# A change to a kernel

A Trainium2 kernel in raw Bass. Each change is traced through the code before it is run; then its result is given, and at the end why.

## The inputs

From the reference program:

~~~python
D_MODEL = 1024
BATCH = 1
SEQ = 512
DEPTH = 1
N_MIXERS = 2
MEM_LEN = 256
D_FF = 2752
LN_EPS = 1e-5
ALPHA = (2 * DEPTH) ** 0.25
BETA_INIT = (8 * DEPTH) ** -0.25
GDN_HEADS = 6
GDN_DK = 128
GDN_DV = 128
GDN_W = GDN_HEADS * GDN_DV
GDN_CONV = 4
GDN_CHUNK = 64
DSA_HEADS = 12
DSA_DH = 64
DSA_W = DSA_HEADS * DSA_DH
DSA_KV_RANK = 256
IDX_HEADS = 8
IDX_DIM = 64
TOPK_MAX = 256
Q_BLOCK = 128
MEM_HEADS = 4
MEM_DH = 64
MEM_W = MEM_HEADS * MEM_DH
GDN_IN = 4 * GDN_W + 2 * GDN_HEADS + MEM_W
DSA_IN = DSA_W + DSA_KV_RANK + IDX_HEADS * IDX_DIM + IDX_DIM + IDX_HEADS + MEM_W
MIX_OUT = GDN_W + MEM_W
kernel_name = "hybrid_gdn_dsa_macaron_deepnorm"
~~~

The reference program's inputs, by name, type and shape:

~~~text
x: float32 [1, 512, 1024]
mem: float32 [1, 256, 1024]
l0_ffn1_w_in: float32 [1024, 5504]
l0_ffn1_w_out: float32 [2752, 1024]
l0_ln1_g: float32 [1024]
l0_ln1_b: float32 [1024]
l0_w_in: float32 [1024, 3340]
l0_conv_w: float32 [4, 2304]
l0_a_log: float32 [6]
l0_dt_bias: float32 [6]
l0_onorm_g: float32 [128]
l0_w_mem_kv: float32 [1024, 512]
l0_w_o: float32 [1024, 1024]
l0_ln2_g: float32 [1024]
l0_ln2_b: float32 [1024]
l0_ffn2_w_in: float32 [1024, 5504]
l0_ffn2_w_out: float32 [2752, 1024]
l0_ln3_g: float32 [1024]
l0_ln3_b: float32 [1024]
l1_ffn1_w_in: float32 [1024, 5504]
l1_ffn1_w_out: float32 [2752, 1024]
l1_ln1_g: float32 [1024]
l1_ln1_b: float32 [1024]
l1_w_in: float32 [1024, 1864]
l1_kv_norm_g: float32 [256]
l1_w_uk: float32 [12, 64, 256]
l1_w_uv: float32 [12, 256, 64]
l1_kidx_ln_g: float32 [64]
l1_kidx_ln_b: float32 [64]
l1_w_mem_kv: float32 [1024, 512]
l1_w_o: float32 [1024, 1024]
l1_ln2_g: float32 [1024]
l1_ln2_b: float32 [1024]
l1_ffn2_w_in: float32 [1024, 5504]
l1_ffn2_w_out: float32 [2752, 1024]
l1_ln3_g: float32 [1024]
l1_ln3_b: float32 [1024]
~~~

## The kernel

This version passes the check below. Parts that the changes do not touch are left out, as marked.

~~~python
from contextlib import ExitStack
import concourse.bass as bass
from concourse import mybir
P = 128
T = 512
D = 1024
F = 2752
KC = D // P
TC = T // P
FC = F // P
FR = F - FC * P
NB_IN = 2 * FC + 1
NB_OUT = FC + 1
RING = 4
ALPHA = 2.0 ** 0.25
LN_EPS = 1e-5
H = 6
G = 2
HG = H // G
TAPS = 4
LEVELS = 7
M = 256
MC = M // P
# ... lines 24 to 29 stand in the diff
ALU = mybir.AluOpType
ACT = mybir.ActivationFunctionType
# ... lines 32 to 40 stand in the diff
        def sb(name, shape, dt=F32):
            return ctx.enter_context(nc.sbuf_tensor(name, shape, dt))
        def sem(name):
            return ctx.enter_context(nc.semaphore(name))
        w_raw = sb("w_raw", [P, RING, D])
        w_hi = sb("w_hi", [P, RING, D], F32R)
        w_lo = sb("w_lo", [P, RING, D], F32R)
        xT_hi = sb("xT_hi", [P, KC, T], F32R)
        xT_lo = sb("xT_lo", [P, KC, T], F32R)
# ... lines 50 to 52 left out
        ident = sb("ident", [P, P])
# ... lines 54 to 62 left out
        shift = sb("shift", [P, TC])
        wba = sb("wba", [P, KC, NBA])
        wba_hi = sb("wba_hi", [P, KC, NBA], F32R)
        wba_lo = sb("wba_lo", [P, KC, NBA], F32R)
        conv_rows = sb("conv_rows", [TAPS * 3 * H, P])
        conv_w = sb("conv_w", [P, TAPS, 3 * H])
        onorm = sb("onorm", [P, 1])
# ... lines 70 to 76 stand in the diff
            return nc.alloc_sbuf_tensor_at(name, shape, dt, offset=zoff + offset)
        z = placed("z", 0, [P, TC, D])
        memT_hi = placed("memT_hi", 0, [P, KC, M], F32R)
        memT_lo = placed("memT_lo", 8192, [P, KC, M], F32R)
        HREG = 16384
        h = placed("h", HREG, [P, FC + 1, T])
        h_hi = placed("h_hi", HREG + 45056, [P, RING, T], F32R)
        h_lo = placed("h_lo", HREG + 53248, [P, RING, T], F32R)
        silu_g = placed("silu_g", HREG + 61440, [P, 2, T])
        chan = placed("chan", HREG, [P, NC, T])
        qm = placed("qm", HREG + 49152, [P, 2, T])
# ... lines 88 to 97 stand in the diff
        decay = group_buffers("decay", 0)
        amat = group_buffers("amat", 2 * UB)
        qk = group_buffers("qk", 4 * UB)
# ... lines 101 to 103 left out
        invT = group_buffers("invT", HREG + 57344)
# ... lines 105 to 111 left out
        ps = ctx.enter_context(nc.psum_tensor("ps", [P, 8, T], F32))
# ... lines 113 to 115 left out
        block_done = sem("block_done")
# ... lines 117 to 128 left out
        small_loaded = sem("small_loaded")
# ... lines 130 to 134 left out
        xT_hi_ready = sem("xT_hi_ready")
        xT_lo_ready = sem("xT_lo_ready")
        const_ready = sem("const_ready")
# ... lines 138 to 145 stand in the diff
        conv_step = sem("conv_step")
        conv_done = sem("conv_done")
        chan_ready = sem("chan_ready")
        gate_ready = sem("gate_ready")
# ... lines 150 to 156 stand in the diff
        probT_ready = sem("probT_ready")
        pv_done = sem("pv_done")
        cat_hi_ready = sem("cat_hi_ready")
        cat_lo_ready = sem("cat_lo_ready")
        col_vec = sem("col_vec")
# ... lines 162 to 164 left out
        gcol_ready = sem("gcol_ready")
# ... lines 166 to 196 left out
        def by_k(n, width=P):
            return w_raw[:, n % RING, :].rearrange("p (k c) -> p k c", k=KC)[:, :, 0:width]
# ... lines 199 to 202 left out
        def by_tokens(m):
            return ps[:, 2 * m:2 * m + 2, :].rearrange("p b (k t) -> p (b k) t", t=P)
        def col(j):
            return cols[:, j, :]
        def col_ht(j):
            return cols[:, j, :].rearrange("p (h t) -> p h t", h=H)
# ... lines 209 to 227 left out
        def _(sp):
            def load(n, dst, src, i=0):
                if n >= RING:
                    sp.wait_ge(hi_ready, n - RING + 1 + RING * i)
                    sp.wait_ge(lo_ready, n - RING + 1 + RING * i)
                sp.dma_start(dst, src).then_inc(raw_loaded[n % RING], 16)
            def load_x(m):
                sp.dma_start(z[:, m, :], a["x"][0, m * P:(m + 1) * P, :]).then_inc(x_loaded[m], 16)
            def ffn_loads(base, w_in, w_out):
# ... lines 237 to 261 left out
                with sp.Fori(0, FC // RING) as i:
                    for j in range(RING):
                        load(n + j, w_raw[:, (n + j) % RING, :], out_rows[:, bass.ds(i * RING + j, 1), :], i)
                for f in range(FC // RING * RING, FC):
                    load(n + f, w_raw[:, (n + f) % RING, :], out_rows[:, f, :])
# ... lines 267 to 280 stand in the diff
            ffn_loads(FFN2, a["l0_ffn2_w_in"], a["l0_ffn2_w_out"])
            for m in range(TC):
                sp.wait_ge(xtok_ready, 2 * TC + m + 1)
                sp.dma_start(out[0, m * P:(m + 1) * P, :], z[:, m, :]).then_inc(out_stored, 16)
            sp.wait_ge(out_stored, 16 * TC)
        @block.gpsimd
        def _(pool):
            made = [0]
            def step(ins):
                made[0] += 1
                ins.then_inc(const_ready, 1)
                pool.wait_ge(const_ready, made[0])
# ... lines 293 to 299 left out
            pool.dma_start(wba[:, :, :], a["l0_w_in"].rearrange("(k p) c -> p k c", p=P)[:, :, NC * P:NC * P + NBA])\
                .then_inc(small_loaded, 16)
            pool.dma_start(conv_rows[:, :], a["l0_conv_w"].rearrange("j (c p) -> (j c) p", p=P)).then_inc(small_loaded, 16)
            pool.dma_start(onorm[:, :], a["l0_onorm_g"].rearrange("(p o) -> p o", o=1)).then_inc(small_loaded, 16)
            pool.dma_start(a_log[:, :], a["l0_a_log"].partition_broadcast(P)).then_inc(small_loaded, 16)
            pool.dma_start(dt_bias[:, :], a["l0_dt_bias"].partition_broadcast(P)).then_inc(small_loaded, 16)
# ... lines 306 to 326 left out
            def scale_residual(L):
                for m in range(TC):
# ... lines 329 to 332 left out
                    pool.tensor_scalar(ax[:, m, :], z[:, m, :], ALPHA, 1.0, ALU.mult, ALU.mult).then_inc(ax_ready, 1)
            def add_bias(L):
                for m in range(TC):
                    pool.wait_ge(gained, TC * (L - 1) + m + 1)
                    pool.tensor_tensor(z[:, m, :], z[:, m, :], ln_b[:, :], ALU.add).then_inc(xtok_ready, 1)
            def load_gb(L, g, b):
                pool.wait_ge(xtok_ready, TC * L)
                pool.dma_start(ln_g[:, :], g.partition_broadcast(P)).then_inc(gb_loaded, 16)
                pool.dma_start(ln_b[:, :], b.partition_broadcast(P)).then_inc(gb_loaded, 16)
            scale_residual(0)
# ... lines 343 to 358 stand in the diff
                for g in range(G):
                    pool.wait_ge(decay_ready, nth(t, g))
                    pool.tensor_tensor(amat[g][:, :, :], decay[g][:, :, :], mask3(below[:, :]), ALU.mult)
                    if t:
                        pool.wait_ge(o_done, nth(t - 1, g))
                    pool.tensor_tensor(qk[g][:, :, :], decay[g][:, :, :], mask3(tri[:, :]), ALU.mult).then_inc(masks_ready, 1)
                    pool.wait_ge(egrow_ready, nth(t, g))
                    pool.tensor_tensor(qdec[g][:, :, :], qdec[g][:, :, :], group_tiles(NQ, g, t), ALU.mult).then_inc(qdec_ready, 1)
                for lev in range(LEVELS):
                    for g in range(G):
# ... lines 369 to 376 left out
                        pool.tensor_tensor(part[g][lev % 2][:, :, :], amat[g][:, :, :], mask3(level[:, lev, :]),
                                           ALU.mult).then_inc(part_ready, 1)
# ... lines 379 to 382 left out
        def _(act):
            def w_split_hi(n, i=0, rows=P):
                act.wait_ge(raw_loaded[n % RING], raw_count(n) + 16 * i)
                if n >= RING:
                    act.wait_ge(block_done, n - RING + 1 + RING * i)
                act.activation(w_hi[0:rows, n % RING, :], w_raw[0:rows, n % RING, :], ACT.Copy).then_inc(hi_ready, 1)
# ... lines 389 to 456 left out
            act.wait_ge(const_ready, 3)
            boundary(0, FFN1)
            act.wait_ge(small_loaded, 16 * 5)
            act.activation(wba_hi[:, :, :], wba[:, :, :], ACT.Copy).then_inc(ba_split, 1)
            ffn(FFN1, 0)
            boundary(1, MIX)
            def mem_hi(c):
                act.wait_ge(mem_psum, c + 1)
# ... lines 465 to 533 stand in the diff
                    act.wait_ge(grow_done, nth(t, g))
                    if t:
                        act.wait_ge(o_done, nth(t - 1, g))
                    for j in range(HG):
                        ins = act.activation(decay[g][:, j, :], bank3(g, 0)[:, j, :], ACT.Abs, bias=unit(NEGG, g * HG + j, t))
                    ins.then_inc(dist_ready, 1)
                    act.activation(qdec[g][:, :, :], bank3(g, 0), ACT.Exp).then_inc(egrow_ready, 1)
                    act.wait_ge(dist_ready, nth(t, g))
                    act.activation(decay[g][:, :, :], decay[g][:, :, :], ACT.Exp, scale=-1.0).then_inc(decay_ready, 1)
                for g in range(G):
                    act.wait_ge(kq_done, nth(t, g))
                    act.wait_ge(masks_ready, nth(t, g))
                    for j in range(HG):
                        ins = act.activation(decay[g][:, j, :], bank3(g, 3)[:, j, :], ACT.Copy, scale=unit(EDEC, g * HG + j, t))
                    ins.then_inc(kdec_ready, 1)
                    act.wait_ge(vT_done, nth(t, g))
                    for j in range(HG):
                        ins = act.activation(rhs[g][:, j, :], bank3(g, 0)[:, j, :], ACT.Copy, scale=unit(BR, g * HG + j, t))
                    ins.then_inc(vb_ready, 1)
                for lev in range(1, LEVELS):
                    for g in range(G):
                        act.wait_ge(quart_done, nth_level(t, g, lev, 1))
                        act.activation(quart[g][:, :, :], bank3(g, 1), ACT.Copy).then_inc(quart_ready, 1)
                for g in range(G):
                    act.wait_ge(u_done, nth(t, g))
                    act.activation(quart[g][:, :, :], bank3(g, 1), ACT.Copy).then_inc(u_ready, 1)
                for g in range(G):
# ... lines 561 to 566 stand in the diff
            column(col(RO), col(RO), ACT.Sqrt, 5)
            for hh in range(H):
                act.wait_ge(oT_ready, hh + 1)
                act.activation(xT_hi[:, hh, :], chan[:, NG + hh, :], ACT.Copy).then_inc(cat_hi_ready, 1)
            for k in range(RING, KC):
                w_split_hi(WO + k)
# ... lines 573 to 576 left out
        def _(dve):
            steps = [0]
            def then_next(ins):
                steps[0] += 1
                ins.then_inc(dve_step, 1)
                dve.wait_ge(dve_step, steps[0])
            def w_split_lo(n, i=0, rows=P):
                dve.wait_ge(hi_ready, n + 1 + RING * i)
                dve.tensor_tensor(w_lo[0:rows, n % RING, :], w_raw[0:rows, n % RING, :],
                                  w_hi[0:rows, n % RING, :].bitcast(F32), ALU.subtract).then_inc(lo_ready, 1)
            def transposed_lo(L, m):
                dve.wait_ge(xT_hi_ready, TC * L + m + 1)
                dve.tensor_tensor(xT_lo[:, :, m * P:(m + 1) * P], by_tokens(m),
                                  xT_hi[:, :, m * P:(m + 1) * P].bitcast(F32), ALU.subtract).then_inc(xT_lo_ready, 1)
            def ffn(base, hb):
                def gated(f, i=0, rows=P):
                    dve.wait_ge(silu_ready, hb + f + 1 + 2 * i)
                    if rows == P:
                        dve.wait_ge(block_done, base + 2 * f + 2 + RING * i)
# ... lines 596 to 630 left out
            def boundary(L, n0, factor=1.0):
# ... lines 632 to 646 left out
                def gain(m):
                    dve.wait_ge(normed, TC * (L - 1) + m + 1)
                    ins = dve.tensor_tensor(z[:, m, :], z[:, m, :], ln_g[:, :], ALU.mult)
# ... lines 650 to 678 left out
                w_split_lo(n0 + 2)
                w_split_lo(n0 + 3)
                transposed_lo(L, 3)
            boundary(0, FFN1)
            dve.wait_ge(ba_split, 1)
# ... lines 684 to 779 stand in the diff
                    dve.wait_ge(masks_ready, nth(t, g))
                    for j in range(HG):
                        ins = dve.scalar_tensor_tensor(amat[g][:, j, :], bank3(g, 1)[:, j, :], unit(BR2, g * HG + j, t),
                                                       amat[g][:, j, :], ALU.mult, ALU.mult)
                    ins.then_inc(a_ready, 1)
                    dve.tensor_tensor(qk[g][:, :, :], bank3(g, 2), qk[g][:, :, :], ALU.mult).then_inc(qk_ready, 1)
# ... lines 786 to 793 left out
                for lev in range(1, LEVELS):
                    for g in range(G):
                        dve.wait_ge(double_done, nth_level(t, g, lev, 1))
                        ins = dve.tensor_tensor(invT[g][:, :, :], invT[g][:, :, :], bank3(g, 2), ALU.subtract)
                        if lev < LEVELS - 1:
                            ins = dve.tensor_tensor(inv[g][:, :, :], inv[g][:, :, :], bank3(g, 3), ALU.subtract)
                        ins.then_inc(inv_ready, 1)
                if t:
                    for g in range(G):
                        dve.wait_ge(ks_done, nth(t - 1, g))
                        dve.wait_ge(vb_ready, nth(t, g))
                        for j in range(HG):
                            ins = dve.scalar_tensor_tensor(rhs[g][:, j, :], bank3(g, 0)[:, j, :], unit(NBG, g * HG + j, t),
                                                           rhs[g][:, j, :], ALU.mult, ALU.add)
                        ins.then_inc(rhs_ready, 1)
                if t < TC - 1:
                    for g in range(G):
                        dve.wait_ge(supd_done, nth(t, g))
                        dve.wait_ge(o_done, nth(t, g))
                        if t == 0:
                            ins = dve.tensor_copy(state[:, g * HG:(g + 1) * HG, :], bank3(g, 2))
                        else:
                            for j in range(HG):
                                ins = dve.scalar_tensor_tensor(state[:, g * HG + j, :], state[:, g * HG + j, :], unit(EGL, g * HG + j, t),
                                                               bank3(g, 2)[:, j, :], ALU.mult, ALU.add)
                        ins.then_inc(state_ready, 1)
            dve.wait_ge(o_ready, nth(TC - 1, G - 1))
            dve.scalar_tensor_tensor(col(RO), col(SS), 1.0 / P, col(EPSQ), ALU.mult, ALU.add).then_inc(col_vec, 1)
            dve.wait_ge(col_act, 9)
            then_next(dve.reciprocal(col(RO), col(RO)))
            for hh in range(H):
                for t in range(TC):
                    ins = dve.tensor_scalar(tile(NV + hh, t), tile(NV + hh, t), unit(RO, hh, t), None, ALU.mult)
                ins.then_inc(on_ready, 1)
            dve.wait_ge(gate_ready, H)
# ... lines 829 to 835 stand in the diff
                w_split_lo(WO + k)
            boundary(2, FFN2, 1.0)
            ffn(FFN2, FC + 1)
            boundary(3, None, 0.5)
        @block.tensor
        def _(pe):
# ... lines 842 to 845 left out
            def split_mms(dst, w, x, first=True, last=True):
                pe.matmul(dst, w[0], x[0], start=first, stop=False)
                pe.matmul(dst, w[0], x[1], start=False, stop=False)
                return pe.matmul(dst, w[1], x[0], start=False, stop=last)
# ... lines 850 to 852 left out
            def project(n, bank, i=0, part=None):
                block_ready(n, i)
                s = n % RING
                ts = slice(0, T) if part is None else slice(part * T // 2, (part + 1) * T // 2)
                for k in range(KC):
                    ks = slice(k * P, (k + 1) * P)
                    mm = split_mms(ps[:, bank, ts], (w_hi[:, s, ks], w_lo[:, s, ks]), (xT_hi[:, k, ts], xT_lo[:, k, ts]),
                                   k == 0, k == KC - 1)
                if part != 0:
                    mm.then_inc(block_done, 1)
# ... lines 863 to 907 left out
            def ffn(base, hb):
# ... lines 909 to 925 left out
                def out_block(f, i=0):
# ... lines 927 to 932 left out
                    mm.then_inc(block_done, 1)
# ... lines 934 to 947 left out
                    finish(nb + f0, m, blocks, lambda b: acts(f0 + b, P if f0 + b < FC else FR), FR)
                return fin
            pe.wait_ge(const_ready, 2)
# ... lines 951 to 965 stand in the diff
                else:
                    pe.wait_ge(memT_lo_ready, c)
                for k in range(KC):
                    mm = pe.transpose(by_tokens(3)[:, k, :], mem_tok[:, c, k * P:(k + 1) * P], ident[:, :])
                mm.then_inc(mem_psum, 1)
# ... lines 971 to 1004 stand in the diff
                                       (memT_hi[:, k, :], memT_lo[:, k, :]), k == 0, k == KC - 1)
                else:
                    for c in range(MC):
                        for k in range(KC):
                            ks, cs = slice(k * P, (k + 1) * P), slice(c * P, (c + 1) * P)
# ... lines 1010 to 1054 stand in the diff
                        pe.wait_ge(vb_ready, nth(0, g))
                    if t > 1:
                        pe.wait_ge(rhs_ready, nth(t - 2, g))
                    for j in range(HG):
                        mm = pe.matmul(bank3(g, 0)[:, j, :], unit(DEC, g * HG + j, t).to_broadcast([P, P]), tri[:, :],
                                       start=True, stop=True)
                    mm.then_inc(grow_done, 1)
                for g in range(G):
# ... lines 1063 to 1066 left out
                    for j in range(HG):
                        hh = g * HG + j
# ... lines 1069 to 1096 left out
                if t:
                    for g in range(G):
                        pe.wait_ge(vb_ready, nth(t, g))
                        for j in range(HG):
                            hh = g * HG + j
# ... lines 1102 to 1112 left out
                for g in range(G):
# ... lines 1114 to 1119 left out
                    for j in range(HG):
                        hh = g * HG + j
                        if t:
                            pe.matmul(bank3(g, 3)[:, j, :], qdec[g][:, j, :], state[:, hh, :], start=True, stop=False)
                        mm = pe.matmul(bank3(g, 3)[:, j, :], qk[g][:, j, :], quart[g][:, j, :], start=(t == 0), stop=True)
                    mm.then_inc(o_done, 1)
            pe.wait_ge(o_ready, nth(TC - 1, G - 1))
            for hh in range(H):
                pe.wait_ge(on_ready, hh + 1)
# ... lines 1129 to 1135 stand in the diff
                block_ready(WO + k)
                for m in range(TC):
                    mm = out_mms(WO + k, m, heads(k), k == 0, False)
                mm.then_inc(block_done, 1)
            boundary(2, lambda m, blocks: finish(WO + RING, m, blocks, lambda b: heads(RING + b)), FFN2)
# ... lines 1141 to 1159 left out
~~~

## The check

Each version is built for the chip and then run in the instruction-level simulator with its race detector on. The run must end, and the outputs must be finite and agree with the reference within bounds. A version can fail by a data race, a semaphore race, a deadlock, NaN or inf, wrong values, a read of memory that it has not written, or a refusal by the build. The simulator fills memory that was never written with NaN and refuses most reads of bytes that still belong to an earlier tile.

## Change 1, to the kernel above

~~~diff
--- before.py
+++ after.py
@@ -24,6 +24,7 @@
 MDH = 64
 NQ, NK, NV, NG = 0, H, 2 * H, 3 * H
 NC = 4 * H
+HP = 2
 NBA = 2 * H
 F32 = mybir.dt.float32
 F32R = mybir.dt.float32r
@@ -32,9 +33,11 @@
 AX = mybir.AxisListType
 FFN1 = 0
 MIX = FFN1 + NB_IN + NB_OUT
-QM = MIX + NC
-KV = QM + 2
-WO = KV + 4
+GATE = MIX
+QM = GATE + H
+KV = QM + HP
+QKV = KV + 2 * HP
+WO = QKV + 3 * H
 FFN2 = WO + KC
 def build(nc, a, out):
     with ExitStack() as ctx:
@@ -70,7 +73,9 @@
         a_log = sb("a_log", [P, H])
         dt_bias = sb("dt_bias", [P, H])
         cols = sb("cols", [P, 29, H * TC])
-        small = sb("small", [P, 8, 2])
+        neg_max = sb("neg_max", [P, 2, 2 * HP])
+        prob_sum = sb("prob_sum", [P, 2 * HP])
+        qm_now = sb("qm_now", [P, HP, P])
         zoff = (nc.sbuf_base + 31) // 32 * 32
         sb("fence", [P, 16384 + 65536 + 9216 + 32], mybir.dt.uint8)
         def placed(name, offset, shape, dt=F32):
@@ -88,10 +93,11 @@
         km = placed("km", HREG + 53248, [P, 2, M])
         vm = placed("vm", HREG + 55296, [P, MC, M])
         sq = placed("sq", HREG + 57344, [P, 2, T])
-        prob = placed("prob", HREG + 61440, [P, 2, 2, M])
+        prob = placed("prob", HREG + 61440, [P, 2 * HP, M])
+        ba_rows = placed("ba_rows", HREG + 61440, [NBA, T])
         EXT = HREG + 65536
         mem_tok = placed("mem_tok", EXT, [P, MC, D])
-        probT = placed("probT", EXT, [P, 2, 2 * MC, P])
+        probT = placed("probT", EXT, [P, 2 * HP * MC, P])
         UB = HG * P * 4
         def group_buffers(name, offset):
             return [placed(f"{name}{g}", offset + g * UB, [P, HG, P]) for g in range(G)]
@@ -138,8 +144,11 @@
         out_stored = sem("out_stored")
         ba_split = sem("ba_split")
         conv_psum = sem("conv_psum")
-        conv_w_ready = sem("conv_w_ready")
         ba_done = sem("ba_done")
+        ba_copied = sem("ba_copied")
+        baT_done = sem("baT_done")
+        qm_copied = sem("qm_copied")
+        mem_o_ready = sem("mem_o_ready")
         mem_psum = sem("mem_psum")
         memT_hi_ready = sem("memT_hi_ready")
         memT_lo_ready = sem("memT_lo_ready")
@@ -150,7 +159,9 @@
         sq_ready = sem("sq_ready")
         ssq_done = sem("ssq_done")
         scores_done = sem("scores_done")
+        max_ready = sem("max_ready")
         negmax_ready = sem("negmax_ready")
+        recip_ready = sem("recip_ready")
         exp_ready = sem("exp_ready")
         prob_ready = sem("prob_ready")
         probT_done = sem("probT_done")
@@ -267,14 +278,18 @@
                 load(n + FC, w_raw[0:FR, (n + FC) % RING, :], w_out[FC * P:F, :])
             ffn_loads(FFN1, a["l0_ffn1_w_in"], a["l0_ffn1_w_out"])
             mix_cols = a["l0_w_in"].rearrange("(k p) c -> p k c", p=P)
-            with sp.Fori(0, NC // RING) as i:
-                for j in range(RING):
-                    load(MIX + j, by_k(MIX + j), mix_cols[:, :, bass.ds((i * RING + j) * P, P)], i)
-            for j in range(2):
+            for c in range(H):
+                load(GATE + c, by_k(GATE + c), mix_cols[:, :, (NG + c) * P:(NG + c + 1) * P])
+            for j in range(HP):
                 load(QM + j, by_k(QM + j), mix_cols[:, :, NC * P + NBA + j * P:NC * P + NBA + (j + 1) * P])
             kv_cols = a["l0_w_mem_kv"].rearrange("(k p) c -> p k c", p=P)
-            for j in range(4):
+            for j in range(2 * HP):
                 load(KV + j, by_k(KV + j), kv_cols[:, :, j * P:(j + 1) * P])
+            with sp.Fori(0, 3 * H // RING) as i:
+                for j in range(RING):
+                    load(QKV + j, by_k(QKV + j), mix_cols[:, :, bass.ds((i * RING + j) * P, P)], i)
+            for c in range(3 * H // RING * RING, 3 * H):
+                load(QKV + c, by_k(QKV + c), mix_cols[:, :, c * P:(c + 1) * P])
             o_rows = a["l0_w_o"].rearrange("(k p) d -> p k d", p=P)
             for k in range(KC):
                 load(WO + k, w_raw[:, (WO + k) % RING, :], o_rows[:, k, :])
@@ -343,16 +358,25 @@
             add_bias(1)
             scale_residual(1)
             load_gb(1, a["l0_ln2_g"], a["l0_ln2_b"])
+            pool.wait_ge(small_loaded, 16 * 5)
+            for hh in range(H):
+                pool.wait_ge(chan_ready, hh + 1)
+                pool.tensor_scalar(chan[:, NG + hh, :], chan[:, NG + hh, :], onorm[:, 0:1], 1.0,
+                                   ALU.mult, ALU.mult).then_inc(gate_ready, 1)
+            def queries(t):
+                if t:
+                    pool.wait_ge(scores_done, t)
+                else:
+                    pool.wait_ge(chan_ready, H + HP)
+                pool.tensor_copy(qm_now[:, :, :], qm[:, :, t * P:(t + 1) * P]).then_inc(qm_copied, 1)
+            queries(0)
             for c in range(2 * H):
-                pool.wait_ge(chan_ready, c + 1)
+                if c % RING == 2:
+                    queries(c // RING + 1)
+                pool.wait_ge(chan_ready, QKV - MIX + c + 1)
                 if c >= 2:
                     pool.wait_ge(ssq_done, c - 1)
                 pool.tensor_tensor(sq[:, c % 2, :], chan[:, c, :], chan[:, c, :], ALU.mult).then_inc(sq_ready, 1)
-            pool.wait_ge(small_loaded, 16 * 5)
-            for hh in range(H):
-                pool.wait_ge(chan_ready, NG + hh + 1)
-                pool.tensor_scalar(chan[:, NG + hh, :], chan[:, NG + hh, :], onorm[:, 0:1], 1.0,
-                                   ALU.mult, ALU.mult).then_inc(gate_ready, 1)
             def mask3(m):
                 return m.unsqueeze(1).to_broadcast([P, HG, P])
             for t in range(TC):
@@ -465,69 +489,72 @@
                 if c == 0:
                     act.wait_ge(ax_ready, 2 * TC)
                 act.activation(memT_hi[:, :, c * P:(c + 1) * P], by_tokens(3), ACT.Copy).then_inc(memT_hi_ready, 1)
+            def gate(c):
+                act.wait_ge(block_done, GATE + c + 1)
+                act.activation(chan[:, NG + c, :], ps[:, c if c < RING else c % 2, :], ACT.Silu).then_inc(chan_ready, 1)
+                w_split_hi(GATE + c + RING)
             def channel(c, i=0):
-                if c < NG:
-                    act.wait_ge(conv_done, c + 1 + RING * i)
-                    dst = chan[:, c, :] if isinstance(i, int) else chan[:, bass.ds(c + RING * i, 1), :]
-                    act.activation(dst, dst, ACT.Silu).then_inc(chan_ready, 1)
-                elif c < NC:
-                    act.wait_ge(block_done, MIX + c + 1 + RING * i)
-                    act.activation(chan[:, c, :], ps[:, c % 4, :], ACT.Silu).then_inc(chan_ready, 1)
-                elif c < NC + 2:
-                    act.wait_ge(block_done, MIX + c + 1)
-                    act.activation(qm[:, c - NC, :], ps[:, c % 4, :], ACT.Copy).then_inc(chan_ready, 1)
-                w_split_hi(MIX + c + 4, i)
-            channel(0)
-            mem_hi(0)
-            channel(1)
-            channel(2)
-            channel(3)
-            mem_hi(1)
-            with act.Fori(0, 3) as i:
-                for j in range(RING):
-                    channel(RING + j, i)
-            for c in range(4 * RING, NC + 2):
-                channel(c)
-            for j in range(4):
-                act.wait_ge(block_done, KV + j + 1)
-                if j < 2:
-                    act.activation(km[:, j, :], ps[:, (NC + 2 + j) % 4, 0:M], ACT.Copy).then_inc(chan_ready, 1)
-                else:
-                    act.activation(vm[:, :, (j - 2) * P:(j - 1) * P], ps[:, (NC + 2 + j) % 4, 0:M].rearrange("p (c n) -> p c n", c=MC),
-                                   ACT.Copy).then_inc(chan_ready, 1)
-                w_split_hi(WO + j)
+                w_split_hi(QKV + c + RING, i)
+                act.wait_ge(conv_done, c + 1 + RING * i)
+                dst = chan[:, c, :] if isinstance(i, int) else chan[:, bass.ds(c + RING * i, 1), :]
+                act.activation(dst, dst, ACT.Silu).then_inc(chan_ready, 1)
             def column(dst, src, func, need, scale=1.0):
                 act.wait_ge(col_vec, need)
                 act.activation(dst, src, func, scale=scale).then_inc(col_act, 1)
-            column(col(EA), col(AA), ACT.Exp, 1)
-            column(col(EB), col(BC), ACT.Exp, 1, -1.0)
-            column(a_log[:, :], a_log[:, :], ACT.Exp, 1)
-            column(col(LNU), col(U1), ACT.Ln, 2)
+            for c in range(3):
+                gate(c)
+            mem_hi(0)
+            for c in range(3, H):
+                gate(c)
+            mem_hi(1)
+            for j in range(HP):
+                act.wait_ge(block_done, QM + j + 1)
+                act.activation(qm[:, j, :], ps[:, j % 2, :], ACT.Copy).then_inc(chan_ready, 1)
+                w_split_hi(QM + j + RING)
+                if j == 0:
+                    column(col(EA), col(AA), ACT.Exp, 1)
+                    column(col(EB), col(BC), ACT.Exp, 1, -1.0)
+                    column(a_log[:, :], a_log[:, :], ACT.Exp, 1)
+            for j in range(2 * HP):
+                act.wait_ge(block_done, KV + j + 1)
+                if j < HP:
+                    act.activation(km[:, j, :], ps[:, j % 2, 0:M], ACT.Copy).then_inc(chan_ready, 1)
+                else:
+                    act.activation(vm[:, :, (j - HP) * P:(j - HP + 1) * P], ps[:, j % 2, 0:M].rearrange("p (c n) -> p c n", c=MC),
+                                   ACT.Copy).then_inc(chan_ready, 1)
+                w_split_hi(KV + j + RING)
+                if j == 0:
+                    column(col(LNU), col(U1), ACT.Ln, 2)
             act.wait_ge(gcol_ready, 1)
             column(col(EG), col(GCUM), ACT.Exp, 2)
             column(col(EGL), col(GL), ACT.Exp, 2)
             column(col(EDEC), col(DGL), ACT.Exp, 2)
+            def attend(c, i=0):
+                act.wait_ge(negmax_ready, i + 1)
+                for e in range(2):
+                    for hp in range(HP):
+                        u = e * HP + hp
+                        ins = act.activation(prob[:, u, :], ps[:, 4 + e, hp * M:(hp + 1) * M], ACT.Exp,
+                                             bias=neg_max[:, 1, u:u + 1], scale=MDH ** -0.5, accum_out=prob_sum[:, u:u + 1])
+                ins.then_inc(exp_ready, 1)
+                k = i if c == 2 else 0
+                channel(c, k)
+                channel(c + 1, k)
+                act.wait_ge(probT_done, i + 1)
+                act.activation(probT[:, :, :], by_tokens(3), ACT.Copy).then_inc(probT_ready, 1)
+                channel(c + 2, k)
+                act.wait_ge(pv_done, i + 1)
+                act.activation(qm[:, :, bass.ds(i * P, P)], ps[:, 3, 0:HP * P].rearrange("p (h n) -> p h n", h=HP), ACT.Copy)\
+                    .then_inc(mem_o_ready, 1)
+                channel(c + 3, k)
+            channel(0)
+            channel(1)
+            with act.Fori(0, TC - 1) as i:
+                attend(2, i)
+            attend(3 * H - RING, TC - 1)
             column(col(RR), col(R2), ACT.Sqrt, 3)
-            def exps(s):
-                act.wait_ge(negmax_ready, s + 1)
-                if s >= 2:
-                    act.wait_ge(probT_done, s - 1)
-                for e in range(2):
-                    ins = act.activation(prob[:, s % 2, e, :], ps[:, 4 + 2 * (s % 2) + e, 0:M], ACT.Exp,
-                                         bias=small[:, 2 + s % 2, e:e + 1], scale=MDH ** -0.5,
-                                         accum_out=small[:, 4 + s % 2, e:e + 1])
-                ins.then_inc(exp_ready, 1)
-            exps(0)
-            for s in range(2 * TC):
-                if s + 1 < 2 * TC:
-                    exps(s + 1)
-                t, hp = divmod(s, 2)
-                act.wait_ge(probT_done, s + 1)
-                if s >= 2:
-                    act.wait_ge(pv_done, s - 1)
-                act.activation(probT[:, s % 2, :, :].rearrange("p c n -> p (c n)"), ps[:, 0, :], ACT.Copy).then_inc(probT_ready, 1)
-                act.wait_ge(pv_done, s + 1)
-                act.activation(xT_hi[:, H + hp, t * P:(t + 1) * P], ps[:, 1, 0:P], ACT.Copy).then_inc(cat_hi_ready, 1)
+            act.wait_ge(mem_o_ready, TC)
+            act.activation(xT_hi[:, H:KC, :], qm[:, :, :], ACT.Copy).then_inc(cat_hi_ready, 1)
             act.wait_ge(col_vec, 4)
             for t in range(TC):
                 for g in range(G):
@@ -561,6 +588,8 @@
                     act.wait_ge(o_done, nth(t, g))
                     if t:
                         act.wait_ge(o_ready, nth(t - 1, g))
+                    else:
+                        act.wait_ge(cat_lo_ready, 1)
                     for j in range(HG):
                         act.activation(squares[:, g * HG + j, :], bank3(g, 3)[:, j, :], ACT.Square, accum_out=unit(SS, g * HG + j, t))
                     act.activation(group_tiles(NV, g, t), bank3(g, 3), ACT.Copy).then_inc(o_ready, 1)
@@ -684,96 +713,99 @@
             dve.tensor_tensor(wba_lo[:, :, :], wba[:, :, :], wba_hi[:, :, :].bitcast(F32), ALU.subtract).then_inc(ba_split, 1)
             ffn(FFN1, 0)
             boundary(1, MIX, 0.5)
-            dve.wait_ge(conv_psum, 1)
-            then_next(dve.tensor_copy(conv_w[:, :, :].rearrange("p j c -> p (j c)"), ps[:, 5, 0:TAPS * 3 * H]))
-            dve.wait_ge(ba_done, 1)
-            ba = ps[:, 4, 0:TC * NBA].rearrange("p (t w h) -> p w h t", t=TC, w=2)
-            dve.tensor_copy(col_ht(BC), ba[:, 0])
-            then_next(dve.tensor_tensor(col_ht(GA), ba[:, 1], dt_bias[:, :].unsqueeze(2).to_broadcast([P, H, TC]), ALU.add))
-            dve.scalar_tensor_tensor(col(AA), col(GA), -1.0, col(GA), ALU.mult, ALU.min).then_inc(col_vec, 1)
             def mem_lo(c):
                 dve.wait_ge(memT_hi_ready, c + 1)
                 dve.tensor_tensor(memT_lo[:, :, c * P:(c + 1) * P], by_tokens(3),
                                   memT_hi[:, :, c * P:(c + 1) * P].bitcast(F32), ALU.subtract).then_inc(memT_lo_ready, 1)
             def conv(c, i=0):
-                if c >= NG:
-                    w_split_lo(MIX + c + 4, i)
-                    return
-                dve.wait_ge(block_done, MIX + c + 1 + RING * i)
+                dve.wait_ge(block_done, QKV + c + 1 + RING * i)
                 at = c if isinstance(i, int) else bass.ds(c + RING * i, 1)
                 def y(s):
                     return chan[:, at, s:T]
                 def tap(j):
                     return conv_w[:, j, c:c + 1] if isinstance(i, int) else conv_w[:, j, bass.ds(c + RING * i, 1)]
                 for s in range(TAPS):
-                    src = ps[:, c % 4, 0:T - s]
+                    src = ps[:, c % 2, 0:T - s]
                     if s == 0:
                         ins = dve.tensor_scalar(y(0), src, tap(TAPS - 1), None, ALU.mult)
                     else:
                         dve.wait_ge(conv_step, (TAPS - 1) * (c + (0 if isinstance(i, int) else RING * i)) + s)
                         ins = dve.scalar_tensor_tensor(y(s), src, tap(TAPS - 1 - s), y(s), ALU.mult, ALU.add)
                     ins.then_inc(conv_step if s < TAPS - 1 else conv_done, 1)
-                w_split_lo(MIX + c + 4, i)
-            conv(0)
+                w_split_lo(QKV + c + RING, i)
+            for c in range(3):
+                w_split_lo(GATE + c + RING)
             mem_lo(0)
-            conv(1)
-            conv(2)
-            conv(3)
+            w_split_lo(GATE + 3 + RING)
+            dve.wait_ge(conv_psum, 1)
+            dve.tensor_copy(conv_w[:, :, :].rearrange("p j c -> p (j c)"), ps[:, 5, 0:TAPS * 3 * H])
+            dve.wait_ge(ba_done, 1)
+            dve.tensor_copy(ba_rows[:, :], ps[0:NBA, 4, :]).then_inc(ba_copied, 1)
+            w_split_lo(GATE + 4 + RING)
+            w_split_lo(GATE + 5 + RING)
             mem_lo(1)
-            with dve.Fori(0, 3) as i:
-                for j in range(RING):
-                    conv(RING + j, i)
-            for c in range(4 * RING, NC + 2):
-                conv(c)
-            for j in range(RING):
-                w_split_lo(WO + j)
+            dve.wait_ge(baT_done, 1)
+            ba = ps[:, 5, P:P + TC * NBA].rearrange("p (t w h) -> p w h t", t=TC, w=2)
+            dve.tensor_copy(col_ht(BC), ba[:, 0])
+            then_next(dve.tensor_tensor(col_ht(GA), ba[:, 1], dt_bias[:, :].unsqueeze(2).to_broadcast([P, H, TC]), ALU.add))
+            dve.scalar_tensor_tensor(col(AA), col(GA), -1.0, col(GA), ALU.mult, ALU.min).then_inc(col_vec, 1)
+            w_split_lo(QM + RING)
+            w_split_lo(QM + 1 + RING)
             dve.wait_ge(col_act, 3)
             dve.tensor_scalar(col(U1), col(EA), 1.0, None, ALU.add).then_inc(col_vec, 1)
             then_next(dve.tensor_scalar(col(EB1), col(EB), 1.0, None, ALU.add))
             then_next(dve.reciprocal(col(BETA), col(EB1)))
+            dve.wait_ge(col_vec, 2)
             then_next(dve.scalar_tensor_tensor(col(CORR), col(U1), 1.0, col(EA), ALU.subtract, ALU.subtract))
             then_next(dve.reciprocal(col(RU), col(U1)))
             then_next(dve.tensor_tensor(col(CORR), col(CORR), col(RU), ALU.mult))
+            w_split_lo(KV + RING)
+            w_split_lo(KV + 1 + RING)
             dve.wait_ge(col_act, 4)
             then_next(dve.tensor_tensor(col(SP), col(LNU), col(CORR), ALU.subtract))
             then_next(dve.scalar_tensor_tensor(col(SP), col(GA), 0.0, col(SP), ALU.max, ALU.add))
             dve.scalar_tensor_tensor(col_ht(DEC), col_ht(SP), -1.0, a_log[:, :].unsqueeze(2).to_broadcast([P, H, TC]),
                                      ALU.mult, ALU.mult).then_inc(g_ready, 1)
+            w_split_lo(KV + 2 + RING)
             dve.wait_ge(gcum_done, 1)
             dve.tensor_copy(col(GCUM), ps[:, 4, 64:64 + H * TC])
             then_next(dve.tensor_copy(col(GL), ps[:, 4, 96:96 + H * TC]))
             dve.tensor_scalar(col(NEGG), col(GCUM), -1.0, None, ALU.mult)
             dve.tensor_tensor(col(DGL), col(GL), col(GCUM), ALU.subtract).then_inc(gcol_ready, 1)
-            dve.wait_ge(ssq_done, 2 * H)
-            ssq = ps[:, 5, 128:128 + 2 * H * TC]
-            then_next(dve.tensor_scalar(col(KK), ssq[:, H * TC:2 * H * TC], 1e-6, None, ALU.add))
-            dve.reciprocal(col(R2), col(KK)).then_inc(col_vec, 1)
-            then_next(dve.tensor_scalar(col(EPSQ), ssq[:, 0:H * TC], 1e-6, LN_EPS * P, ALU.add, ALU.mult))
+            w_split_lo(KV + 3 + RING)
+            def attend(c, i=0):
+                k = i if c == 2 else 0
+                dve.wait_ge(scores_done, i + 1)
+                dve.tensor_reduce(neg_max[:, 0, :], ps[:, 4:6, :].rearrange("p e (h m) -> p (e h) m", h=HP), AX.X, ALU.max)\
+                    .then_inc(max_ready, 1)
+                dve.wait_ge(max_ready, i + 1)
+                dve.tensor_scalar(neg_max[:, 1, :], neg_max[:, 0, :], -(MDH ** -0.5), None, ALU.mult).then_inc(negmax_ready, 1)
+                conv(c, k)
+                dve.wait_ge(exp_ready, i + 1)
+                dve.reciprocal(prob_sum[:, :], prob_sum[:, :]).then_inc(recip_ready, 1)
+                dve.wait_ge(recip_ready, i + 1)
+                dve.tensor_tensor(prob[:, :, :], prob[:, :, :], prob_sum[:, :].unsqueeze(2).to_broadcast([P, 2 * HP, M]),
+                                  ALU.mult).then_inc(prob_ready, 1)
+                for j in range(1, RING):
+                    conv(c + j, k)
+                    if c > 2 and j == 1:
+                        dve.wait_ge(ssq_done, 2 * H)
+                        then_next(dve.tensor_scalar(col(KK), ssq[:, H * TC:2 * H * TC], 1e-6, None, ALU.add))
+                        dve.reciprocal(col(R2), col(KK)).then_inc(col_vec, 1)
+                        then_next(dve.tensor_scalar(col(EPSQ), ssq[:, 0:H * TC], 1e-6, LN_EPS * P, ALU.add, ALU.mult))
+            ssq = ps[:, 2, 0:2 * H * TC]
+            conv(0)
+            conv(1)
+            with dve.Fori(0, TC - 1) as i:
+                attend(2, i)
+            attend(3 * H - RING, TC - 1)
             dve.wait_ge(col_act, 8)
             dve.tensor_tensor(col(BR), col(BETA), col(RR), ALU.mult)
+            dve.wait_ge(col_vec, 3)
             then_next(dve.tensor_tensor(col(BR2), col(BETA), col(R2), ALU.mult))
             dve.scalar_tensor_tensor(col(NBG), col(BR2), -1.0, col(EG), ALU.mult, ALU.mult).then_inc(col_vec, 1)
-            def negmax(s):
-                dve.wait_ge(scores_done, s + 1)
-                if s >= 2:
-                    dve.wait_ge(exp_ready, s - 1)
-                then_next(dve.tensor_reduce(small[:, 6 + s % 2, :], ps[:, 4 + 2 * (s % 2):6 + 2 * (s % 2), 0:M],
-                                            AX.X, ALU.max))
-                dve.tensor_scalar(small[:, 2 + s % 2, :], small[:, 6 + s % 2, :], -(MDH ** -0.5), None, ALU.mult)\
-                    .then_inc(negmax_ready, 1)
-            negmax(0)
-            for s in range(2 * TC):
-                if s + 1 < 2 * TC:
-                    negmax(s + 1)
-                t, hp = divmod(s, 2)
-                dve.wait_ge(exp_ready, s + 1)
-                then_next(dve.reciprocal(small[:, 4 + s % 2, :], small[:, 4 + s % 2, :]))
-                for e in range(2):
-                    ins = dve.tensor_scalar(prob[:, s % 2, e, :], prob[:, s % 2, e, :], small[:, 4 + s % 2, e:e + 1], None, ALU.mult)
-                ins.then_inc(prob_ready, 1)
-                dve.wait_ge(cat_hi_ready, s + 1)
-                dve.tensor_tensor(xT_lo[:, H + hp, t * P:(t + 1) * P], ps[:, 1, 0:P],
-                                  xT_hi[:, H + hp, t * P:(t + 1) * P].bitcast(F32), ALU.subtract).then_inc(cat_lo_ready, 1)
+            dve.wait_ge(cat_hi_ready, 1)
+            dve.tensor_tensor(xT_lo[:, H:KC, :], qm[:, :, :], xT_hi[:, H:KC, :].bitcast(F32), ALU.subtract).then_inc(cat_lo_ready, 1)
             for t in range(TC):
                 for g in range(G):
                     dve.wait_ge(kq_done, nth(t, g))
@@ -829,7 +861,7 @@
             for hh in range(H):
                 dve.wait_ge(oT_done, hh + 1)
                 dve.tensor_tensor(chan[:, NG + hh, :], chan[:, NG + hh, :], ps[:, hh, :], ALU.mult).then_inc(oT_ready, 1)
-                dve.wait_ge(cat_hi_ready, 2 * TC + hh + 1)
+                dve.wait_ge(cat_hi_ready, hh + 2)
                 dve.tensor_tensor(xT_lo[:, hh, :], chan[:, NG + hh, :], xT_hi[:, hh, :].bitcast(F32), ALU.subtract)\
                     .then_inc(cat_lo_ready, 1)
             for k in range(RING, KC):
@@ -951,15 +983,6 @@
             boundary(0, None, FFN1)
             fin = ffn(FFN1, 0)
             boundary(1, fin, MIX)
-            pe.wait_ge(ba_split, 2)
-            pe.wait_ge(const_ready, 4)
-            pe.transpose(ps[:, 5, 0:TAPS * 3 * H], conv_rows[:, :], ident[0:TAPS * 3 * H, 0:TAPS * 3 * H]).then_inc(conv_psum, 1)
-            for t in range(TC):
-                for k in range(KC):
-                    ts = slice(t * P, (t + 1) * P)
-                    mm = split_mms(ps[:, 4, t * NBA:(t + 1) * NBA], (xT_hi[:, k, ts], xT_lo[:, k, ts]),
-                                   (wba_hi[:, k, :], wba_lo[:, k, :]), k == 0, k == KC - 1)
-            mm.then_inc(ba_done, 1)
             def mem_transposes(c):
                 if c == 0:
                     pe.wait_ge(mem_loaded, 16)
@@ -971,34 +994,40 @@
             def sums(c, i=0):
                 pe.wait_ge(sq_ready, c + 1 + RING * i)
                 for t in range(TC):
-                    at = 128 + c * TC + t
-                    dst = ps[:, 5, at:at + 1] if isinstance(i, int) else ps[:, 5, bass.ds(at + RING * TC * i, 1)]
+                    at = c * TC + t
+                    dst = ps[:, 2, at:at + 1] if isinstance(i, int) else ps[:, 2, bass.ds(at + RING * TC * i, 1)]
                     mm = pe.matmul(dst, sq[:, c % 2, t * P:(t + 1) * P], ones[:, 0:1], start=True, stop=True)
                 mm.then_inc(ssq_done, 1)
-            def channel(c, i=0):
-                if c >= RING:
-                    pe.wait_ge(chan_ready, c - RING + 1 + RING * i)
-                project(MIX + c, c % 4, i)
+            def block_to_bank(c, i=0):
+                pe.wait_ge(chan_ready, c - 1 + RING * i)
+                project(MIX + c, c % 2, i)
             mem_transposes(0)
-            sums(0)
-            sums(1)
+            pe.wait_ge(chan_ready, 1)
+            project(GATE + 4, 0)
+            pe.wait_ge(ba_split, 2)
+            pe.wait_ge(const_ready, 4)
+            pe.transpose(ps[:, 5, 0:TAPS * 3 * H], conv_rows[:, :], ident[0:TAPS * 3 * H, 0:TAPS * 3 * H]).then_inc(conv_psum, 1)
+            for k in range(KC):
+                mm = split_mms(ps[0:NBA, 4, :], (wba_hi[:, k, :], wba_lo[:, k, :]), (xT_hi[:, k, :], xT_lo[:, k, :]),
+                               k == 0, k == KC - 1)
+            mm.then_inc(ba_done, 1)
             mem_transposes(1)
-            with pe.Fori(0, 2) as i:
-                for j in range(RING):
-                    channel(RING + j, i)
-                    sums(RING + j - 2, i)
-            for c in range(3 * RING, NC + 2):
-                channel(c)
-                if c - 2 < 2 * H:
-                    sums(c - 2)
+            pe.wait_ge(chan_ready, 2)
+            project(GATE + 5, 1)
+            pe.wait_ge(ba_copied, 1)
+            for t in range(TC):
+                mm = pe.transpose(ps[:, 5, P + t * NBA:P + (t + 1) * NBA], ba_rows[:, t * P:(t + 1) * P], ident[0:NBA, 0:NBA])
+            mm.then_inc(baT_done, 1)
+            for j in range(HP):
+                block_to_bank(QM - MIX + j)
             pe.wait_ge(memT_lo_ready, 2)
-            for j in range(4):
+            for j in range(2 * HP):
                 n = KV + j
-                b = (NC + 2 + j) % 4
-                pe.wait_ge(chan_ready, NC + 2 + j - RING + 1)
+                b = j % 2
+                pe.wait_ge(chan_ready, n - MIX - 1)
                 block_ready(n)
                 s = n % RING
-                if j < 2:
+                if j < HP:
                     for k in range(KC):
                         ks = slice(k * P, (k + 1) * P)
                         mm = split_mms(ps[:, b, 0:M], (w_hi[:, s, ks], w_lo[:, s, ks]),
@@ -1010,45 +1039,48 @@
                             mm = split_mms(ps[:, b, cs], (memT_hi[:, k, cs], memT_lo[:, k, cs]),
                                            (w_hi[:, s, ks], w_lo[:, s, ks]), k == 0, k == KC - 1)
                 mm.then_inc(block_done, 1)
+            block_to_bank(QKV - MIX)
             pe.wait_ge(g_ready, 1)
             pe.wait_ge(const_ready, 6)
             pe.matmul(ps[:, 4, 64:64 + H * TC], tri[:, :], col(DEC), start=True, stop=True)
             pe.matmul(ps[:, 4, 96:96 + H * TC], ones[:, :], col(DEC), start=True, stop=True).then_inc(gcum_done, 1)
-            def scores(s):
-                t, hp = divmod(s, 2)
-                if s >= 2:
-                    pe.wait_ge(exp_ready, s - 1)
-                for e in range(2):
-                    rows = slice(e * MDH, (e + 1) * MDH)
-                    mm = pe.matmul(ps[:, 4 + 2 * (s % 2) + e, 0:M], qm[rows, hp, t * P:(t + 1) * P], km[rows, hp, :],
-                                   start=True, stop=True)
+            block_to_bank(QKV - MIX + 1)
+            pe.wait_ge(gcol_ready, 1)
+            def attend(c, i=0):
+                k = i if c == 2 else 0
+                b = QKV - MIX + c
+                pe.wait_ge(qm_copied, i + 1)
+                for hp in range(HP):
+                    for e in range(2):
+                        rows = slice(e * MDH, (e + 1) * MDH)
+                        mm = pe.matmul(ps[:, 4 + e, hp * M:(hp + 1) * M], qm_now[rows, hp, :], km[rows, hp, :],
+                                       start=True, stop=True)
                 mm.then_inc(scores_done, 1)
-            pe.wait_ge(chan_ready, NC + 6)
-            pe.wait_ge(gcol_ready, 1)
+                for j in range(RING):
+                    block_to_bank(b + j, k)
+                    if c == 2:
+                        sums(j, i)
+                    if j == 1:
+                        pe.wait_ge(prob_ready, i + 1)
+                        for u in range(2 * HP):
+                            for m in range(MC):
+                                mm = pe.transpose(by_tokens(3)[:, u * MC + m, :], prob[:, u, m * P:(m + 1) * P], ident[:, :])
+                        mm.then_inc(probT_done, 1)
+                    if j == 2:
+                        pe.wait_ge(probT_ready, i + 1)
+                        for hp in range(HP):
+                            for e in range(2):
+                                for m in range(MC):
+                                    mm = pe.matmul(ps[e * MDH:(e + 1) * MDH, 3, hp * P:(hp + 1) * P],
+                                                   vm[:, m, (2 * hp + e) * MDH:(2 * hp + e + 1) * MDH],
+                                                   probT[:, (e * HP + hp) * MC + m, :], start=(m == 0), stop=(m == MC - 1))
+                        mm.then_inc(pv_done, 1)
+            with pe.Fori(0, TC - 1) as i:
+                attend(2, i)
+            attend(3 * H - RING, TC - 1)
+            pe.wait_ge(mem_o_ready, TC)
+            pe.wait_ge(conv_done, 3 * H)
             pe.wait_ge(col_vec, 4)
-            scores(0)
-            scores(1)
-            for s in range(2 * TC):
-                t, hp = divmod(s, 2)
-                pe.wait_ge(prob_ready, s + 1)
-                if s:
-                    pe.wait_ge(probT_ready, s)
-                for e in range(2):
-                    for c in range(MC):
-                        q = e * MC + c
-                        mm = pe.transpose(ps[:, 0, q * P:(q + 1) * P], prob[:, s % 2, e, c * P:(c + 1) * P], ident[:, :])
-                mm.then_inc(probT_done, 1)
-                if s + 2 < 2 * TC:
-                    scores(s + 2)
-                pe.wait_ge(probT_ready, s + 1)
-                if s:
-                    pe.wait_ge(cat_lo_ready, s)
-                for e in range(2):
-                    for c in range(MC):
-                        mm = pe.matmul(ps[e * MDH:(e + 1) * MDH, 1, 0:P], vm[:, c, (2 * hp + e) * MDH:(2 * hp + e + 1) * MDH],
-                                       probT[:, s % 2, e * MC + c, :], start=(c == 0), stop=(c == MC - 1))
-                mm.then_inc(pv_done, 1)
-            pe.wait_ge(cat_lo_ready, 2 * TC)
             for t in range(TC):
                 for g in range(G):
                     if t == 1:
@@ -1129,7 +1161,7 @@
                 for t in range(TC):
                     mm = pe.transpose(ps[:, hh, t * P:(t + 1) * P], tile(NV + hh, t), ident[:, :])
                 mm.then_inc(oT_done, 1)
-            pe.wait_ge(cat_lo_ready, 2 * TC + H)
+            pe.wait_ge(cat_lo_ready, 1 + H)
             def heads(k):
                 return xT_hi[:, k, :], xT_lo[:, k, :]
             for k in range(RING):
~~~

### Trace

1. Hunks in diff order.
 - Constants: blocks become GATE 65, QM 71, KV 73, QKV 77, WO 95, FFN2 103.
 - SBUF: `small` goes; `neg_max`, `prob_sum`, `qm_now` (1 KiB) come. `prob` and `probT` change shape, and `ba_rows` overlays `prob`.
 - Semaphores: `conv_w_ready` goes; six are added.
 - SP: loads gates, queries, kv, then q/k/v.
 - Pool: gates first, `queries(t)`, then squares.
 - ACT: `gate`, `channel`, `attend`, one copy into `xT_hi[:, H:KC]`, a `cat_lo_ready` wait before squares.
 - DVE: splits between the small steps, `attend` with conv, one `xT_lo` subtract, `cat_hi_ready` at `hh + 2`.
 - PE: projections on banks 0 and 1, ba transposed, sums in bank 2, attention in banks 3 to 7.

2. Block counts. 65+6+2+4+18 = 95, the same WO as before (65+24+2+4). ACT hi splits run gate 69..74, QM 75..76, KV 77..80, channel 81..98, then 99. DVE lo splits run 69, 70, 71, 72, 73, 74, 75, 76, 77, 78, 79, 80, then conv gives 81..98. SP's loop covers QKV+0..15, the tail 16 and 17. The sequences agree.

3. Bank reuse on 0 and 1. GATE+4 waits `chan_ready` 1 and GATE+5 waits 2: gates 0 and 1 have been read. `block_to_bank(6)` waits 5, gate 4, bank 0. KV0 waits 73-65-1 = 7, the first QM read, bank 0. QKV0 (c=12) waits 11, the third kv block, bank 0. In the loop c=14 waits 13, channel 0. The last, c=29, waits 28, channel 15, bank 1. ACT finishes silu only after `conv_done`, so the DVE reads are included. Closed.

4. Does the startup deadlock? PE project 69 needs lo 69, from hi 69 after block 65: available. PE then does ba and `mem_transposes(1)`, which needs `mem_lo(0)`, queued on DVE before anything that needs ba. DVE's lo 73 needs ACT gate 4, which needs block 69. DVE's lo 74 needs block 70, whose lo was written earlier. `baT_done` follows block 70 and `ba_copied`, both ahead of lo 74 or independent of it. ACT's first column waits `col_vec` 1, which DVE gives before lo 75. LNU needs `col_vec` 2, given before lo 77. DVE waits `gcum_done` with lo 77..79 done; PE needs lo 77 and `chan_ready` 11. PE block 78 needs lo 78 and `chan_ready` 12. No cycle.

5. The attention loop, i=0. PE scores wait `qm_copied` 1; Pool gives it after `chan_ready` 8. DVE reduces, then `conv(2)` waits block 79, which PE issues next (lo 79 exists). Its lo 83 needs ACT `channel(2)`, which comes after the exps; those need only `negmax_ready`. DVE then gives `prob_ready` 1; PE, after block 80 and `sums(1)`, transposes. ACT does channels 2 and 3, then the probT copy. PE block 81 waits `chan_ready` 15, then `sums(2)`: Pool's c=2 first runs `queries(1)`, which waits `scores_done` 1, already met. PV follows; ACT channel 4 needs block 81, channel 5 needs block 82, issued after PV. It advances.

6. Middle and last trips. At i=1 PE needs `qm_copied` 2, given at Pool c=2. Pool c=6 waits `scores_done` 2, met at the start of trip 1. At i=2, `sums(3, 2)` is c=11, needing channel 11, ACT's second in that trip. In trip 3 static blocks are 91..94, and DVE's `ssq_done` 12 was reached in trip 2. `conv_step` targets are 3c+s with 3 increments per channel, continuous across the static and loop forms. The `ssq` name is bound before the first call of `attend`.

7. Reused buffers in the loop. Could scores i+1 overwrite banks 4 and 5 while ACT reads them? PE has passed `prob_ready`, which follows `exp_ready`. `prob`: ACT passed `probT_done`. `probT`: ACT passed `pv_done`. Bank 3: the next PV waits the next `probT_ready`, issued by ACT behind its bank-3 copy, and the Trainium skill gives ScalarE a strict FIFO queue. `neg_max[:, 1]` is rewritten after `exp_ready`; `prob_sum` after DVE's next `negmax_ready`. `qm_now` waits `scores_done`. Each has its line.

8. PSUM rules. Scores from row halves e=0 and e=1 go to banks 4 and 5, so these two row tiles never access one bank at the same time, which the Trainium skill's PSUM page requires. PV uses column halves in bank 3; hp=0's pair ends before hp=1's start clears bits, and clearing leaves the data. Sums in bank 2 are single matmuls, so their 48 columns survive. Indices agree: reduce gives (e h), exp uses `e * HP + hp`, transposes `u * MC + m`, PV the same.

9. ba path. Output `ps[0:NBA, 4, :]` is 12 partitions by 512, one bank. `ba_rows` is written by DVE, read by PE after `ba_copied`; its bytes become `prob` only after `scores_done`, behind those transposes. Columns P..P+47 of bank 5 do not touch conv's 72, whose copy DVE issued before `ba_copied`. `conv_w` lost its `then_next`. Is its later read ordered? DVE waits several later `dve_step` values, the way `col(GCUM)` relies on the step of the copy behind it. Closed.

10. Column counters. `col_act`: 3, 4, 7, 8, then 9. `col_vec`: AA, U1, R2, NBG = 4. CORR reads U1 after `wait_ge(col_vec, 2)`; BR2 reads R2 after 3. Matches.

11. Handover. ACT reads `qm` after `mem_o_ready` 4; xT reads have ended because channel 17's split waited block 94. DVE subtracts after `cat_hi_ready` 1. PE formerly waited for `cat_lo_ready` 2 * TC; now it waits `mem_o_ready`, `conv_done` 18 and `col_vec` 4, covering banks 0 to 7. Which recurrence buffers lie on `qm`'s bytes stands in left-out lines. The printed `decay`, `amat`, `qk` lie in the first 9216 bytes and `invT` at HREG+57344, clear of `qm` at +49152..53248; squares have a `cat_lo_ready` guard. Final counts: `hh + 2` and 1+H agree.

12. Space growth is about 1 KiB; the total cannot be formed.

13. Forecast: no fault is found in the printed lines. The riskiest new access is the `qm` read by DVE after PE has been released, guarded for squares by `act.wait_ge(cat_lo_ready, 1)`. A buffer in the left-out lines is the residual risk. A pass is expected.

Verdict before the run: it passes the check (chance of passing: 77 in 100).

### Result

The version passed the check.

## Why change 1 passed

A near version deadlocked:

~~~text
DeadlockException: Deadlock detected!
simulate(): machine quiescent with 44 timeline(s) still parked — deadlock:
  core 0 I-1262: parked on SemWait { wait: SyncWait { sync_type: semaphore, id: 106, ant_name: Some("block_done"), wait_mode: sem_ge_imm, wait_value: Some(93), wait_reg: None }, receive_overhead_ns: 8 }
  core 0 I-2524: parked on SemWait { wait: SyncWait { sync_type: semaphore, id: 106, ant_name: Some("block_done"), wait_mode: sem_ge_imm, wait_value: Some(93), wait_reg: None }, receive_overhead_ns: 7 }
[cut]
~~~

From that version to this one:

~~~diff
--- before.py
+++ after.py
@@ -1061,6 +1061,4 @@
                     if c == 2:
                         sums(j, i)
-                    elif j < 2:
-                        sums(c - 2 + j)
                     if j == 1:
                         pe.wait_ge(prob_ready, i + 1)
~~~

The easiest break is the count of squares against sums. Pool's `for c in range(2 * H):` raises `sq_ready` 12 times. In `attend` on PE, `if c == 2:` admits `sums(j, i)` for j 0 to 3 and i 0 to 2, so the last is c = 11, waiting `sq_ready` 12. The static `attend(3 * H - RING, TC - 1)` has c = 14 and issues none.

The near version added `elif j < 2:` with `sums(c - 2 + j)`. At c = 14 that is `sums(12)`, waiting `sq_ready` 13, which nothing raises. PE has issued block 91 by then and stops before block 92, so `block_done` stays at 92. Two waiters need 93: DVE's `conv(15)`, QKV + 15 + 1, and ACT's `w_split_hi` of block 96 in `channel(15)`, 96 - 4 + 1. The two parked instructions in the message wait `block_done` 93, so they are likely these two; the printed part does not name engines or PE's own wait.

The deciding rule comes from the code: a wait value must not exceed the increments issued.

On a chip. No chip run of this version is shown, and a pass in the simulator leaves that open.

The trace in hindsight. The forecast was right. Step 6 decided it: it put the last sum at c = 11 and `ssq_done` at 12, which equals Pool's 12 squares, though it did not quote the `if c == 2:` that keeps the static trip free of sums. Step 11 left open which recurrence buffers in the left-out lines share `qm`'s bytes, and step 12 could not form the space total; the pass does not name those buffers, but the simulator found no race on them and the build accepted the total. Step 9's `conv_w` ordering holds, since later `dve_step` waits precede `conv(0)`.

To carry over. When a loop's last trips are peeled into a static call, count the consumer's waits over looped and static trips together against the producer's total increments.
